# A change to a kernel

A Trainium2 kernel in raw Bass. Each change is traced through the code before it is run; then its result is given, and at the end why.

## The inputs

From the reference program:

~~~python
D_MODEL = 1024
BATCH = 1
SEQ = 512
DEPTH = 2
CHUNK = 64
D_MIX = D_MODEL
A_WIDTH = D_MIX // 4
A_HEADS = 4
A_HEAD_DIM = A_WIDTH // A_HEADS
A_BLOCK = 128
POOL_WINDOWS = (2, 4, 8, 16)
B_WIDTH = D_MIX // 4
B_GROUP_DIM = B_WIDTH // len(POOL_WINDOWS)
C_WIDTH = D_MIX - A_WIDTH - B_WIDTH
C_HEADS = 8
C_HEAD_DIM = C_WIDTH // C_HEADS
ROPE_BASE = 10000.0
IN_COLS = 2 * A_WIDTH + B_WIDTH + 4 * C_WIDTH
D_FF = ((8 * D_MODEL // 3 + 127) // 128) * 128
CONV_WIDTH = 3
EPS = 1e-6
DEPTH_2 = 1
D_RNN = D_MODEL // 2
RNN_BLOCKS = 8
RNN_BLOCK = D_RNN // RNN_BLOCKS
CONV_WIDTH_2 = 4
LRU_C = 8.0
N_HEADS = 8
HEAD_DIM = 64
N_KV = 2
REP = N_HEADS // N_KV
D_ATT = N_HEADS * HEAD_DIM
CMP_LEN = 32
CMP_STRIDE = 16
CMP_HIDDEN = 256
SLC_BLOCK = 64
SLC_TOPK = 16
WINDOW = 512
Q_BLOCK = 64
D_FF_2 = 4 * D_MODEL
NEG = -1e30
FORCED = 1e4
_drawn_inputs = setup_inputs
def setup_inputs(seed=0):
    out = dict(first_inputs(seed))
    for name, value in second_inputs(seed + 1).items():
        if name != "x":
            out[name + "_2"] = value
    return out
def setup_inputs(seed=0):
    import zlib
    import numpy as np
    out = dict(_drawn_inputs(seed))
    spreads = {}
    factors = {'a_vnorm_g': 5.748, 'lru_ba_2': 56.751, 'lru_bx_2': 25.725, 'cmp_pos_k_2': 8.0}
    for name, (base, spread) in spreads.items():
        noise = np.random.default_rng([zlib.crc32(name.encode()), seed]).standard_normal(out[name].shape)
        drawn = base * np.exp(spread * noise) if base else spread * noise
        out[name] = __import__('jax').numpy.asarray(drawn.astype(out[name].dtype))
    for name, factor in factors.items():
        out[name] = (out[name] * factor).astype(out[name].dtype)
    return out
~~~

## The kernel

This version passes the check below. Parts that the changes do not touch are left out, as marked.

~~~python
import numpy as np
import concourse.bass as bass
from concourse import mybir
from contextlib import ExitStack
F32 = mybir.dt.float32
F32R = mybir.dt.float32r
ALU = mybir.AluOpType
ACT = mybir.ActivationFunctionType
AX = mybir.AxisListType
P = 128
S = 512
D = 1024
KT = D // P
LAYERS = 2
NT = S // P
DFF = 2816
GRP = 2 * P
NG = DFF // GRP
DFF2 = 4096
NG2 = DFF2 // GRP
HD = 64
# ... lines 22 to 24 left out
SLABW = 2048
RING = 3
ADA_SLABS = 24
W_IN, W_OUT = 11, 4
MLP0 = W_IN + W_OUT
LAYER_SLABS = MLP0 + 3 * NG
B2 = LAYERS * LAYER_SLABS
RNN0 = B2 + 3
Q0 = RNN0 + 4
CMP0 = Q0 + 2
# ... lines 35 to 40 stand in the diff
PC_C = PC_FINAL + 8
PC_ADAB = PC_C + 8
# ... lines 43 to 46 left out
PC_RCONV = PC_POSTMLP + 8
PC_BA = PC_RCONV + 20
PC_BX = PC_BA + 4
PC_LAM = PC_BX + 4
# ... lines 51 to 74 left out
def constants():
# ... lines 76 to 91 left out
    half = HD // 2
# ... lines 93 to 102 left out
    for first in range(2):
# ... lines 104 to 118 left out
def build(nc, weights, ada, params, xin, wsT, bsb_in, bw_in, cst1, cst2, gatew, w2k, w2v_in, lruw, yout):
    ctx = ExitStack()
    with ctx:
# ... lines 122 to 130 left out
        def sem(name):
            return ctx.enter_context(nc.semaphore(name))
# ... lines 133 to 135 left out
        wh = keep("wh", [P, RING, SLABW], F32R)
        raw_at = top[0]
        raw = keep("raw", [P, RING, SLABW])
        wl = at("wl", [P, RING, SLABW], F32R, raw_at)
# ... lines 140 to 142 left out
        silu_c = keep("silu_c", [P, KT])
# ... lines 144 to 149 left out
        lru_c = keep("lru_c", [P, 6, 4])
# ... lines 151 to 169 left out
        sqb = at("sqb", [P, 2, S], F32, va_at)
# ... lines 171 to 191 left out
        adab = at("adab", [P, 8, GRP], F32, va_at + 8192)
# ... lines 193 to 244 left out
        ps = ctx.enter_context(nc.psum_tensor("ps", [P, 8, S], F32))
        def bank(b):
# ... lines 247 to 256 stand in the diff
        eps_set = sem("eps_set")
        silu_c_ready = sem("silu_c_ready")
        lru_exp = sem("lru_exp")
        lru_step = sem("lru_step")
# ... lines 261 to 265 left out
        nt_ready, nh_ready, nl_ready = sem("nt_ready"), sem("nh_ready"), sem("nl_ready")
# ... lines 267 to 282 left out
        half_done, mix_added = sem("half_done"), sem("mix_added")
        up_scaled = sem("up_scaled")
# ... lines 285 to 287 left out
        ada_loaded, ada_done, ada_evac = sem("ada_loaded"), sem("ada_done"), sem("ada_evac")
# ... lines 289 to 320 left out
        def past(eng, s, n):
            eng.wait_ge(s, n + 1)
        def col(i, n=1):
            return prm[:, i:i + n] if isinstance(i, int) else prm[:, bass.ds(i, n)]
        def cols(t, i, n):
            return t[:, i:i + n] if isinstance(i, int) else t[:, bass.ds(i, n)]
# ... lines 327 to 330 left out
        bsb_f = bsb[:, :, :].rearrange("p a b -> p (a b)")
# ... lines 332 to 337 stand in the diff
        def _(sp):
            def load(n, s):
                sp.wait_ge(slab_used, n + 1)
# ... lines 341 to 353 stand in the diff
            for n in range(SLABS // RING * RING, SLABS):
                load(n, n % RING)
            for i in range(KT):
                sp.wait_ge(x2_ready, KT + i + 1)
                sp.dma_start(yout[:, i, :], x[:, i, :]).then_inc(stored, 16)
            sp.wait_ge(stored, 16 * KT)
        @block.gpsimd
        def _(pool):
# ... lines 362 to 376 stand in the diff
                low(n, n % RING)
        @block.tensor
        def _(pe):
            pe.sem_inc(slab_used, RING)
            for s in tensor_counts:
                pe.sem_inc(s, 1)
            def product(out, w_hi, w_lo, m_hi, m_lo, start, stop):
# ... lines 384 to 395 stand in the diff
                    w = slice(kt * GRP + m * P, kt * GRP + m * P + P)
                    last = product(bank(b0 + m), wh[:, s, w], wl[:, s, w], xh[:, kt, :], xl[:, kt, :],
# ... lines 398 to 407 stand in the diff
                    for kt in range(KT):
                        w = slice(kt * GRP, (kt + 1) * GRP)
                        last = product(out, xh[:, kt, tok], xl[:, kt, tok], wh[:, s, w], wl[:, s, w], kt == 0, kt == KT - 1)
                last.then_inc(slab_used, 1)
# ... lines 412 to 420 left out
            def sum_added_tokens(nk, th, buf, added=std, b=7):
                pe.wait_ge(sq_added, th * (KT - 2) + (KT - 2))
# ... lines 423 to 428 left out
            def sum_added(nk, th, buf):
                pe.wait_ge(sq_added, th * (KT - 2) + (KT - 2))
# ... lines 431 to 433 left out
            def ada_part(a):
                past(pe, ada_summed, a + 1)
                past(pe, ada_evac, a)
                for m in range(2):
# ... lines 438 to 445 stand in the diff
                        pe.wait_ge(fm_evac, l * len(fm_slabs) + fm_slabs.index(c) + 1)
                    else:
                        pe.wait_ge(tm_evac, l * len(tm_slabs) + tm_slabs.index(c) + 1)
                for c in range(W_IN):
# ... lines 450 to 459 stand in the diff
                        pe.wait_ge(rstd_ready, l * 2 + 1)
# ... lines 461 to 494 left out
                with pe.Fori(0, 2) as it:
# ... lines 496 to 522 left out
                    pe.wait_ge(y_evac, l * 8 + it * 4 + 4)
                    pe.matmul(bank(2), head_mean, y_f[:, bass.ds(it * (2 * S), S)], start=True, stop=True).then_inc(mean_ready, 1)
                    ret_values(1, 1)
                    pe.wait_ge(gsq_ready, l * 4 + it + 1)
                    pe.matmul(bank(5), head_mean, ya_f[:, bass.ds(it * S, S)], start=True, stop=True).then_inc(var_ready, 1)
                past(pe, gv_ready, l * 4 + 2)
                for t in range(2):
# ... lines 530 to 536 stand in the diff
                    pe.wait_ge(gsq_ready, l * 4 + t + 3)
                    pe.matmul(bank(6 + t), head_mean, gsq[:, t, :], start=True, stop=True).then_inc(var_ready, 1)
                slab_fm(n0 + W_IN + 1, (W_IN + 1) % RING, bank0[1], kts=others, stop=False)
                for w in range(2):
                    slab_fm(n0 + W_IN + w, (W_IN + w) % RING, bank0[w], fresh=(mix_split, l * 8 + 4), kts=turned[:2], start=False,
                            stop=False)
                for w in range(2):
                    slab_fm(n0 + W_IN + w, (W_IN + w) % RING, bank0[w], fresh=(mix_split, l * 8 + 6), half=half_done,
# ... lines 545 to 557 stand in the diff
                    past(pe, ffn_added, l * 8 * NG + j * 8)
                    for o in range(KT):
                        if o >= 3:
                            past(pe, ffn_added, l * 8 * NG + j * 8 + o - 2)
                        for kt in range(2):
                            w = slice(kt * D + o * P, kt * D + o * P + P)
                            last = product(bank(4 + o % 3), wh[:, s, w], wl[:, s, w], ah[:, par, kt, :], al[:, par, kt, :],
                                           kt == 0, kt == 1)
                        last.then_inc(down_done if o < KT - 1 else slab_used, 1)
                up(0, n0 + MLP0, MLP0 % RING, fresh=(nl_ready, l * 2 * KT + KT))
                pe.wait_ge(std_ready, l * 2 + 2)
                ada_part(l * NG)
# ... lines 570 to 579 stand in the diff
            sum_added_tokens(5, 5, sqb2, added=rstd, b=6)
# ... lines 581 to 583 left out
            for c in range(CMP0 - B2):
# ... lines 585 to 623 left out
            for kv in range(2):
# ... lines 625 to 631 stand in the diff
                        ml = kkl[:, kv, :, 2 * a:2 * a + 16 * (CMPC - 1) + 1:16]
                        for m in range(2):
                            w = slice(a8 * GRP + m * P, a8 * GRP + m * P + P)
                            out = ps[:, 2 + 4 * kv + m, 0:2 * CMPC].rearrange("p (g c) -> p g c", g=2)
                            last = product(out, wh[:, s, w], wl[:, s, w], mh, ml, a == 0, a == 15)
                    last.then_inc(slab_used, 1)
# ... lines 638 to 735 left out
            def up2(g, n, s, fresh=None):
                past(pe, rl_ready, g * 2)
# ... lines 738 to 744 stand in the diff
                        past(pe, y2_added, g * 8 + o - 3)
                    for kt in range(2):
                        w = slice(kt * D + o * P, kt * D + o * P + P)
                        last = product(bank(2 + o % 4), wh[:, s, w], wl[:, s, w], ah2[:, par, kt, :], al2[:, par, kt, :],
                                       kt == 0, kt == 1)
                    last.then_inc(down2_done if o < KT - 1 else slab_used, 1)
# ... lines 751 to 760 left out
        def _(act):
# ... lines 762 to 765 left out
            def high(n, s, third):
                act.wait_ge(raw_loaded[s], third * 16 + 16)
                act.activation(wh[:, s, :], raw[:, s, :], ACT.Copy).then_inc(hi_made, 1)
            def used(n):
                act.wait_ge(slab_used, n + 1 + RING)
            def ahead(c, base, thirds):
                high(base + c + RING, (c + RING) % RING, thirds + (c + RING) // RING)
            def square(nk, i, buf, src, alone=None, th=None, gain=1.0):
                if i >= 2 and alone is not None:
                    act.wait_ge(sq_used, alone * KT + i - 1)
                elif i >= 2:
                    act.wait_ge(sq_added, th * (KT - 2) + max(1, i - 2))
                act.activation(buf[:, i % 2, :], src[:, i, :], ACT.Square, scale=gain).then_inc(sq_ready, 1)
            def root(th=None):
                if th is None:
                    act.wait_ge(sq_used, KT)
                else:
                    act.wait_ge(sum_done, th + 1)
                act.activation(std[:, :], bank(7), ACT.Sqrt, bias=eps[:, :], scale=1.0 / D).then_inc(std_ready, 1)
            def root_tokens(th):
                act.wait_ge(sum_done, th + 1)
                act.activation(inv_tok[:, 0, :], ps[:, 7, 0:NT], ACT.Sqrt, bias=eps[:, :], scale=1.0 / D).then_inc(std_ready, 1)
            def highs(sk, buf, shift):
                for i in range(KT):
                    act.wait_ge(nt_ready, (sk - 2 * LAYERS) * KT + i + 1)
                    act.activation(xh[:, i, :], buf[:, i % 2, :], ACT.Identity, bias=mod[:, shift + i:shift + i + 1])\
# ... lines 792 to 815 stand in the diff
                    for hh in range(2):
                        h = slice(HD * hh, HD * hh + HD)
                        act.activation(kpad[h, p, hh, :], k[h, 2 * it + p, :], ACT.Copy)
                    act.activation(vcur[:, p, :, :], vr[:, :, (2 * it + p) * P:(2 * it + p + 1) * P], ACT.Copy).then_inc(staged, 1)
                for c in range(W_IN):
                    used(n0 + c)
                    b0 = 2 * (c % 2)
# ... lines 823 to 837 left out
                    if c in (9, 10):
                        act.wait_ge(fm_evac, l * 7 + c - 3)
                        for i in (2 * (c - 9), 2 * (c - 9) + 1):
                            act.activation(sg[:, i, :], sg[:, i, :], ACT.Silu).then_inc(sg_ready, 1)
                    if c == 1:
# ... lines 843 to 845 left out
                        last.then_inc(vss_ready, 1)
# ... lines 847 to 852 stand in the diff
                        for p in range(2):
                            stage_pair(0, p)
                act.wait_ge(tables_loaded, 16 * 3)
                act.activation(bw_cur[:, :, :].rearrange("p a b -> p (a b)"), cols(bw_f, l * 256, 256), ACT.Copy).then_inc(bw_ready, 1)
                for g in range(4):
                    act.wait_ge(pool_ready, l * 4 + g + 1)
                    h = slice(HD * (g % 2), HD * (g % 2) + HD)
                    act.activation(pooled[h, g // 2, :], ps[h, g, :], ACT.Copy).then_inc(pooled_ready, 1)
                for j in range(2):
                    act.wait_ge(ya_ready, l * 2 + j + 1)
                    act.activation(xh[:, j, :], ya[:, j, :], ACT.Copy).then_inc(mix_hi, 1)
                for j in range(2):
                    act.wait_ge(yb_ready, l * 2 + j + 1)
                    act.activation(xh[:, 2 + j, :], bank(4 + j), ACT.Copy, scale=col(l * PC_LN + (PC_L + 10 + j))).then_inc(mix_hi, 1)
# ... lines 867 to 880 left out
                for turn, i in enumerate(turn_order):
# ... lines 882 to 886 left out
                    act.activation(xh[:, 4 + i, :], y[:, i, :], ACT.Copy).then_inc(mix_hi, 1)
# ... lines 888 to 907 stand in the diff
                    c = l * PC_CONVN + j * 16 + (PC_CONV + r * 4)
                    past(act, up_scaled, l * 4 * NG + j * 4 + r + 1)
                    act.activation(cv[:, r, :], upb[:, r, :], ACT.Identity, bias=col(c + 3), scale=col(c + 2)).then_inc(cv_init, 1)
                def mlp_step(j, base, thirds, c, par):
                    used(base + c)
# ... lines 913 to 916 left out
                    for r in range(2):
                        act.activation(cv[:, r, :], cv[:, r, :], ACT.Silu).then_inc(sil_ready, 1)
# ... lines 919 to 922 left out
                    for r in range(2):
                        past(act, a_ready, l * 2 * NG + j * 2 + r + 1)
                        act.activation(ah[:, par, r, :], ab[:, r, :], ACT.Copy).then_inc(ah_ready, 1)
                mlp_step(0, n0, n3, MLP0, 0)
                with act.Fori(0, (NG - 1) // 2) as it:
                    for v in range(2):
                        j = it * 2 + (1 + v)
                        base, thirds, c = n0 + it * 6, n3 + it * 2, MLP0 + 2 + 3 * v
                        ada_load(l * NG + j)
                        mlp_step(j, base, thirds, c, (1 + v) % 2)
                        used(base + c + 2)
# ... lines 934 to 940 stand in the diff
            for dst, src in ((t2[:, :], cst2), (gw[:, :, :], gatew), (w2kp[:, :, :, :], w2k), (w2v[:, :, :], w2v_in),
                             (lru[:, :, :, :], lruw)):
                act.dma_start(dst, src).then_inc(tables2_loaded, 16)
            for t in range(ADA_SLABS - LAYERS * NG):
                act.dma_start(adab_tail[:, t, :, :].rearrange("p k c -> p (k c)"), ada[LAYERS * NG + t, :, :]).then_inc(ada_loaded, 16)
            act.wait_ge(inv_step, 2)
            act.activation(inv_tok[:, 3, :], inv_tok[:, 2, :], ACT.Sqrt, bias=eps[:, :], scale=1.0 / D).then_inc(std_ready, 1)
            highs(4, nt2, shift=0)
            act.wait_ge(tables2_loaded, 16 * 5)
            act.activation(gwh[:, :, :], gw[:, :, :], ACT.Copy).then_inc(gwh_ready, 1)
# ... lines 951 to 954 left out
            for c in range(CMP0 - B2):
                n = B2 + c
                used(n)
                b0 = 2 * (c % 2)
                for m in range(2):
# ... lines 960 to 965 left out
                    elif c in (3, 4):
                        i = 2 * (c - 3) + m
                        act.activation(cx[:, i, :], bank(b0 + m), ACT.Identity, bias=col(PC_RCONV + 5 * i + 4),
                                       scale=col(PC_RCONV + 5 * i + 3)).then_inc(cx_init, 1)
# ... lines 970 to 1135 left out
            for i in range(KT):
                past(act, y2_added, 8 * NG2 - 8 + i + 1)
                square(8, i, sqb2, ymix, th=7)
            root_tokens(7)
        @block.vector
        def _(dve):
# ... lines 1142 to 1168 stand in the diff
                    ins = dve.tensor_tensor(into[:, :], buf[:, 0, :], buf[:, 1, :], ALU.add)
                else:
                    dve.wait_ge(sq_added, th * (KT - 2) + i - 1)
                    ins = dve.tensor_tensor(into[:, :], into[:, :], buf[:, i % 2, :], ALU.add)
                ins.then_inc(sq_added, 1)
            def inverse(nk):
                dve.wait_ge(std_ready, nk + 1)
                dve.reciprocal(rstd[:, :], std[:, :]).then_inc(rstd_ready, 1)
                dve.wait_ge(rstd_ready, nk + 1)
            def inverse_tokens(nk, k):
                dve.wait_ge(std_ready, nk + 1)
                dve.reciprocal(inv_tok[:, 1, :], inv_tok[:, 0, :]).then_inc(rstd_ready, 1)
# ... lines 1181 to 1183 left out
            def diagonals(row):
                dve.tensor_tensor(rstd[:, :].rearrange("p (i t) -> p i t", i=NT),
# ... lines 1186 to 1193 stand in the diff
            def normalise(sk, buf, gain, shift, by):
                def low(i):
                    dve.wait_ge(nh_ready, sk * KT + i + 1)
                    dve.scalar_tensor_tensor(xl[:, i, :], buf[:, i % 2, :], mod[:, shift + i:shift + i + 1],
                                             xh[:, i, :].bitcast(F32), ALU.add, ALU.subtract).then_inc(nl_ready, 1)
                for i in range(KT):
                    if i >= 2:
                        dve.wait_ge(nl_ready, sk * KT + i - 1)
                    dve.scalar_tensor_tensor(buf[:, i % 2, :], x[:, i, :], gain(i), by, ALU.mult, ALU.mult).then_inc(nt_ready, 1)
# ... lines 1203 to 1205 left out
            def ada_sum(a, buf, loaded):
                dve.wait_ge(ada_loaded, loaded * 16)
                past(dve, ada_done, a)
                for kt in range(KT):
                    if kt == 0:
                        ins = dve.tensor_scalar(ada_acc[:, :], buf[:, 0, :], silu_c[:, 0:1], None, ALU.mult)
                    else:
                        dve.wait_ge(ada_term, a * (KT - 1) + kt)
                        ins = dve.scalar_tensor_tensor(ada_acc[:, :], buf[:, kt, :], silu_c[:, kt:kt + 1], ada_acc[:, :],
                                                       ALU.mult, ALU.add)
                    ins.then_inc(ada_term if kt < KT - 1 else ada_summed, 1)
# ... lines 1217 to 1238 stand in the diff
                        dve.tensor_tensor(rtmp[:, i % 2, :], bank(4 + i % 4), sin, ALU.mult)
                        dve.tensor_tensor(t[:, i % 4, :], t[:, i % 4, :], cos, ALU.mult).then_inc(rope_part, 1)
# ... lines 1241 to 1260 stand in the diff
                        h = slice(HD * hh, HD * hh + HD)
                        o = ya[h, j, :].rearrange("p (i t) -> p i t", i=NT)
                        b = bsb_f[h, bass.ds(l * 256 + j * P, P)].rearrange("p (a t) -> p a t", a=1).broadcast_to((HD, NT, P))
                        dve.scalar_tensor_tensor(o, ps[h, 4:8, j * 256 + hh * P:j * 256 + hh * P + P],
                                                 prm[h, bass.ds(l * PC_LN + (PC_L + 8 + j), 1)], b, ALU.mult, ALU.add).then_inc(ya_part, 1)
# ... lines 1266 to 1269 left out
                for j in range(2):
                    dve.wait_ge(mix_hi, l * 8 + j + 1)
                    dve.tensor_tensor(xl[:, j, :], ya[:, j, :], xh[:, j, :].bitcast(F32), ALU.subtract).then_inc(mix_split, 1)
# ... lines 1273 to 1311 left out
                for half in range(2):
                    turns = [(2 * half + t, turn_order[2 * half + t], (gsq if half else ya)[:, t, :]) for t in range(2)]
                    for turn, i, dev in turns[:2 * half]:
# ... lines 1315 to 1317 left out
                        dve.reciprocal(dev, dev).then_inc(gr_ready, 1)
# ... lines 1319 to 1324 left out
                        dve.wait_ge(yn_ready, l * 4 + turn + 1)
                        dve.tensor_tensor(y[:, i, :], y[:, i, :], sg[:, i, :], ALU.mult).then_inc(gm_ready, 1)
# ... lines 1327 to 1345 stand in the diff
                        dve.wait_ge(slab_used, n + (r // 2 + 1 + RING))
                    dve.tensor_tensor(upb[:, r, :], bank(r), rstd[:, :], ALU.mult).then_inc(up_scaled, 1)
# ... lines 1348 to 1388 left out
                with dve.Fori(0, (NG - 1) // 2) as it:
                    for v in range(2):
                        j = it * 2 + (1 + v)
                        n = n0 + it * 6 + (MLP0 + 2 + 3 * v)
                        def values_part(o):
                            if o < 2:
                                conv_middle(j, 2 + o)
                            elif o < 4:
                                conv_first(j, o)
                            elif o < 6:
# ... lines 1399 to 1417 stand in the diff
            for n, (scale, g) in enumerate(((8, PC_PREMIX), (16, PC_POSTMIX), (32, PC_PREMLP))):
                fold(n, scale, g)
            dve.wait_ge(gains_ready, 1)
            dve.tensor_tensor(gains[:, 0, :], gains[:, 0, :], col(PC_FINAL, KT), ALU.mult).then_inc(gains_ready, 1)
# ... lines 1422 to 1424 left out
            dve.reciprocal(inv_tok[:, 1, :], inv_tok[:, 0, :]).then_inc(rstd_ready, 1)
# ... lines 1426 to 1431 left out
            dve.reciprocal(inv_tok[:, 4, :], inv_tok[:, 3, :]).then_inc(rstd_ready, 1)
# ... lines 1433 to 1438 left out
            normalise(4, nt2, lambda i: gains[:, 0, i:i + 1], shift=0, by=bank(6))
# ... lines 1440 to 1445 stand in the diff
                ada_sum(LAYERS * NG + t, adab_tail[:, t, :, :], ADA_SLABS)
# ... lines 1447 to 1619 left out
                    def activation(o):
                        if o in (1, 2):
                            relu_square(it * 3 + (1 + v), o - 1)
                        if o in (3, 4):
                            relu_low(it * 3 + (1 + v), (1 + v) % 3, o - 3)
# ... lines 1625 to 1636 left out
def kernel(**inputs):
# ... lines 1638 to 1682 left out
    ada = np.stack([slab8(a["ada_w_2"][0][:, i * GRP:(i + 1) * GRP]) for i in range(ADA_SLABS)])
# ... lines 1684 to 1734 left out
~~~

## The check

Each version is built for the chip and then run in the instruction-level simulator with its race detector on. The run must end, and the outputs must be finite and agree with the reference within bounds. A version can fail by a data race, a semaphore race, a deadlock, NaN or inf, wrong values, a read of memory that it has not written, or a refusal by the build. The simulator fills memory that was never written with NaN and refuses most reads of bytes that still belong to an earlier tile.

## Change 1, to the kernel above

~~~diff
--- before.py
+++ after.py
@@ -35,6 +35,7 @@
 WO2 = CMP0 + 4
 FF0 = WO2 + 4
 SLABS = FF0 + 2 * NG2
+OWN = B2 + RING
 PC_L, PC_LN = 0, 24
 PC_CONV, PC_CONVN = 48, 16 * NG
 PC_FINAL = PC_CONV + LAYERS * PC_CONVN
@@ -247,10 +248,12 @@
             return ps[:, b, :]
         raw_loaded = [sem(f"raw_loaded{s}") for s in range(RING)]
         hi_made = sem("hi_made")
-        hi_copied = sem("hi_copied")
         slab_split = sem("slab_split")
+        late_split = sem("late_split")
+        first_loaded, first_hi, first_split = sem("first_loaded"), sem("first_hi"), sem("first_split")
+        xh_used = sem("xh_used")
         slab_used = sem("slab_used")
-        x_loaded = [sem(f"x_loaded{i}") for i in range(2)]
+        x_loaded = [sem(f"x_loaded{i}") for i in range(3)]
         params_loaded, keep1_loaded = sem("params_loaded"), sem("keep1_loaded")
         ws_loaded = sem("ws_loaded")
         tables_loaded = sem("tables_loaded")
@@ -332,6 +335,7 @@
         ws_f = ws[:, :, :].rearrange("p a b -> p (a b)")
         bw_f = bw[:, :, :].rearrange("p a b -> p (a b)")
         turn_order = (0, 2, 1, 3)
+        mix_bank = (2, 0, 2, 4)
         soffs = [0, 512, 896, 1152]
         sbank = [(0, 0), (1, 0), (2, 0), (1, 384)]
         @block.sync
@@ -341,13 +345,16 @@
                 sp.dma_start(raw[:, s, :], cols_dram(n)).then_inc(raw_loaded[s], 16)
             def cols_dram(n):
                 return weights[n, :, :] if isinstance(n, int) else weights[bass.ds(n, 1), :, :].rearrange("a p c -> p (a c)")
-            load(0, 0)
+            half = SLABW // 2
+            sp.wait_ge(slab_used, 1)
+            sp.dma_start(raw[:, 0, 0:half], weights[0, :, 0:half]).then_inc(first_loaded, 16)
             for i in range(2):
-                f = slice(i * KT // 2, (i + 1) * KT // 2)
-                sp.dma_start(x[:, f, :], xin[:, f, :]).then_inc(x_loaded[i], 16)
+                sp.dma_start(x[:, 2 * i:2 * i + 2, :], xin[:, 2 * i:2 * i + 2, :]).then_inc(x_loaded[i], 16)
+            sp.dma_start(raw[:, 0, half:SLABW], weights[0, :, half:SLABW]).then_inc(raw_loaded[0], 16)
+            sp.dma_start(x[:, 4:KT, :], xin[:, 4:KT, :]).then_inc(x_loaded[2], 16)
             load(1, 1)
+            load(2, 2)
             sp.dma_start(ws[:, :, :], wsT).then_inc(ws_loaded, 16)
-            load(2, 2)
             with sp.Fori(1, SLABS // RING) as i:
                 for s in range(RING):
                     load(i * RING + s, s)
@@ -362,15 +369,8 @@
             pool.memset(kpad[:, :, :, :], 0.0).then_inc(kpad_zero, 1)
             def low(n, s):
                 pool.wait_ge(hi_made, n + 1)
-                pool.tensor_tensor(wl[:, s, :], raw[:, s, :], wh[:, s, :].bitcast(F32), ALU.subtract).then_inc(slab_split, 1)
-            low(0, 0)
-            pool.wait_ge(raw_loaded[1], 16)
-            pool.tensor_copy(wh[:, 1, :], raw[:, 1, :]).then_inc(hi_copied, 1)
-            pool.wait_ge(hi_copied, 1)
-            pool.sem_inc(hi_made, 1)
-            low(1, 1)
-            low(2, 2)
-            with pool.Fori(1, SLABS // RING) as i:
+                pool.tensor_tensor(wl[:, s, :], raw[:, s, :], wh[:, s, :].bitcast(F32), ALU.subtract).then_inc(late_split, 1)
+            with pool.Fori(OWN // RING, SLABS // RING) as i:
                 for s in range(RING):
                     low(i * RING + s, s)
             for n in range(SLABS // RING * RING, SLABS):
@@ -384,12 +384,21 @@
                 pe.matmul(out, w_hi, m_hi, start=start, stop=False)
                 pe.matmul(out, w_hi, m_lo, start=False, stop=False)
                 return pe.matmul(out, w_lo, m_hi, start=False, stop=stop)
-            def slab_fm(n, s, b0, fresh=None, half=None, kts=tuple(range(KT)), start=True, stop=True):
-                pe.wait_ge(slab_split, n + 1)
+            def split(n):
+                if isinstance(n, int) and n < OWN:
+                    return slab_split, n + 1
+                return late_split, n + (1 - OWN)
+            def slab_fm(n, s, b0, fresh=None, half=None, kts=tuple(range(KT)), start=True, stop=True, first=False, free=None, ready=None):
+                if not first:
+                    pe.wait_ge(*(ready or split(n)))
                 order = [(m, i) for m in range(2) for i in range(len(kts))]
-                if fresh is not None:
+                if fresh is not None or free is not None:
                     order.sort(key=lambda o: o[1])
                 for m, i in order:
+                    if first and m == 0 and i == 0:
+                        pe.wait_ge(first_split, 1)
+                    if first and m == 0 and i == KT // 2:
+                        pe.wait_ge(*split(n))
                     if fresh is not None and m == 0:
                         pe.wait_ge(fresh[0], fresh[1] + i + 1)
                     kt = kts[i]
@@ -398,10 +407,12 @@
                                    start and i == 0, stop and i == len(kts) - 1)
                     if half is not None and m == 0 and i == len(kts) - 1:
                         last.then_inc(half, 1)
+                    elif free is not None and m == 1 and i < len(kts) - 1:
+                        last.then_inc(free, 1)
                 if stop:
                     last.then_inc(slab_used, 1)
             def slab_tm(n, s, b0):
-                pe.wait_ge(slab_split, n + 1)
+                pe.wait_ge(*split(n))
                 for i in range(NT):
                     out = ps[:, b0 + i // 2, (i % 2) * GRP:(i % 2 + 1) * GRP]
                     tok = slice(i * P, (i + 1) * P)
@@ -438,8 +449,7 @@
                     last = pe.matmul(ps[:, 7, m:m + 1], ada_acc[:, m * P:(m + 1) * P], ones[:, 0:1], start=True, stop=True)
                 last.then_inc(ada_done, 1)
             fm_slabs, tm_slabs = (0, 3, 4, 5, 6, 9, 10), (1, 2, 7, 8)
-            pe.wait_ge(keep1_loaded, 16)
-            with pe.Fori(0, LAYERS) as l:
+            for l in range(LAYERS):
                 n0 = l * LAYER_SLABS
                 def evacuated(c):
                     if c in fm_slabs:
@@ -450,10 +460,13 @@
                     if c >= 2:
                         evacuated(c - 2)
                     if c in fm_slabs:
-                        slab_fm(n0 + c, c % RING, 2 * (c % 2), fresh=(nl_ready, l * 2 * KT) if c == 0 else None)
+                        slab_fm(n0 + c, c % RING, 2 * (c % 2), fresh=(nl_ready, l * 2 * KT) if c == 0 else None,
+                                first=c == 0 and l == 0)
                     else:
                         slab_tm(n0 + c, c % RING, 2 * (c % 2))
                     if c == 0:
+                        if l == 0:
+                            pe.wait_ge(keep1_loaded, 16)
                         past(pe, ada_evac, l * NG)
                         sum_added(l * 2, l * 2, sqb)
                     if c == 1:
@@ -530,7 +543,7 @@
                     pe.wait_ge(y_evac, l * 8 + 4 * t + 6)
                     pe.matmul(bank(4 + t), head_mean, y[:, 2 * t + 1, :], start=True, stop=True).then_inc(mean_ready, 1)
                 others, turned = (0, 1, 2, 3), tuple(4 + i for i in turn_order)
-                bank0 = [2 * ((W_IN + w) % 2) for w in range(W_OUT)]
+                bank0 = mix_bank
                 pe.wait_ge(mix_split, l * 8 + 4)
                 slab_fm(n0 + W_IN, W_IN % RING, bank0[0], kts=others, stop=False)
                 for t in range(2):
@@ -545,13 +558,14 @@
                             kts=turned[2:], start=False)
                 for w in range(2, W_OUT):
                     pe.wait_ge(mix_added, l * KT + 2 * (w - 1))
-                    slab_fm(n0 + W_IN + w, (W_IN + w) % RING, bank0[w], half=half_done)
+                    slab_fm(n0 + W_IN + w, (W_IN + w) % RING, bank0[w], half=half_done, free=xh_used if w == W_OUT - 1 else None)
                 def up(j, n, s, fresh=None):
-                    past(pe, up_scaled, l * 4 * NG + j * 4)
-                    slab_fm(n, s, 0, fresh)
+                    past(pe, up_scaled, l * 4 * NG + j * 4 - 2 if fresh is None else l * 4 * NG)
+                    slab_fm(n, s, 0, fresh, ready=(slab_split, n + 1))
                     if fresh is not None:
                         sum_added(l * 2 + 1, l * 2 + 1, sqb)
-                    slab_fm(n + 1, (s + 1) % RING, 2)
+                    past(pe, up_scaled, l * 4 * NG + j * 4)
+                    slab_fm(n + 1, (s + 1) % RING, 2, ready=(slab_split, n + 2))
                 def down(j, par, n, s):
                     past(pe, act_split, l * 2 * NG + j * 2 + 2)
                     pe.wait_ge(slab_split, n + 1)
@@ -570,10 +584,10 @@
                 with pe.Fori(0, (NG - 1) // 2) as it:
                     for v in range(2):
                         j = it * 2 + (1 + v)
-                        n = n0 + it * 6 + (MLP0 + 2 + 3 * v)
+                        n = it * 6 + (n0 + MLP0 + 2 + 3 * v)
                         up(j, n, (MLP0 + 2) % RING)
                         down(it * 2 + v, v, n + 2, (MLP0 + 4) % RING)
-                        ada_part(l * NG + j)
+                        ada_part(j + l * NG)
                 down(NG - 1, 0, n0 + (LAYER_SLABS - 1), (LAYER_SLABS - 1) % RING)
             past(pe, ada_evac, LAYERS * NG)
             sum_added_tokens(4, 4, sqb)
@@ -625,7 +639,7 @@
                 for part in range(2):
                     n = CMP0 + 2 * kv + part
                     s = n % RING
-                    pe.wait_ge(slab_split, n + 1)
+                    pe.wait_ge(*split(n))
                     for a8 in range(8):
                         a = part * 8 + a8
                         mh = kkh[:, kv, :, 2 * a:2 * a + 16 * (CMPC - 1) + 1:16]
@@ -738,7 +752,7 @@
                 slab_fm(n, s, 0, fresh)
             def down2(g, par, n, s):
                 past(pe, act2_split, g * 2 + 2)
-                pe.wait_ge(slab_split, n + 1)
+                pe.wait_ge(*split(n))
                 past(pe, y2_added, g * 8)
                 for o in range(KT):
                     if o >= 4:
@@ -792,24 +806,27 @@
                        .then_inc(nh_ready, 1)
             def high_x(i, gain):
                 act.activation(xh[:, i, :], x[:, i, :], ACT.Copy, scale=gain).then_inc(nh_ready, 1)
+            half = SLABW // 2
+            act.wait_ge(first_loaded, 16)
+            act.activation(wh[:, 0, 0:half], raw[:, 0, 0:half], ACT.Copy).then_inc(first_hi, 1)
             act.wait_ge(params_loaded, 16)
-            act.activation(silu_c[:, :], col(PC_C, KT), ACT.Silu).then_inc(silu_c_ready, 1)
-            act.wait_ge(lru_step, 1)
-            act.activation(lru_c[:, 1, :], lru_c[:, 0, :], ACT.Exp, scale=-1.0).then_inc(lru_exp, 1)
-            act.wait_ge(eps_set, 1)
-            high(0, 0, 0)
             for i in range(KT):
-                if i % (KT // 2) == 0:
-                    act.wait_ge(x_loaded[i // (KT // 2)], 16)
+                if i in (0, 2, 4):
+                    act.wait_ge(x_loaded[i // 2], 16)
+                if i == 4:
+                    act.wait_ge(raw_loaded[0], 16)
+                    act.activation(wh[:, 0, half:SLABW], raw[:, 0, half:SLABW], ACT.Copy).then_inc(hi_made, 1)
+                high_x(i, col(PC_L + i))
+            high(1, 1, 0)
+            for i in range(KT):
                 square(0, i, sqb, x, th=0)
             for dst, src in ((t1[:, :], cst1[:, C1_KEEP:C1_N]), (bsb[:, :, :], bsb_in), (bw[:, :, :], bw_in)):
                 act.dma_start(dst, src).then_inc(tables_loaded, 16)
-            with act.Fori(0, LAYERS) as l:
+            for l in range(LAYERS):
                 n0 = l * LAYER_SLABS
                 n3 = l * (LAYER_SLABS // RING)
-                for i in range(KT):
-                    high_x(i, col(l * PC_LN + (PC_L + i)))
                 high(n0 + 2, 2, n3)
+                act.wait_ge(eps_set, 1)
                 root(th=l * 2)
                 def stage_pair(it, p):
                     act.wait_ge(pv_done, l * 8 + (it * 4 + 2 * p + 1))
@@ -847,6 +864,10 @@
                         act.wait_ge(vss_ready, l + 1)
                         act.activation(vss[:, 1, :], vss[:, 0, :], ACT.Sqrt, bias=eps[:, :], scale=1.0 / GRP).then_inc(vstd_ready, 1)
                     ahead(c, n0, n3)
+                    if c == 3 and l == 0:
+                        act.activation(silu_c[:, :], col(PC_C, KT), ACT.Silu).then_inc(silu_c_ready, 1)
+                        act.wait_ge(lru_step, 1)
+                        act.activation(lru_c[:, 1, :], lru_c[:, 0, :], ACT.Exp, scale=-1.0).then_inc(lru_exp, 1)
                     if c == 9:
                         act.wait_ge(kpad_zero, 1)
                         act.wait_ge(rope_done, l * 8 + 8)
@@ -888,20 +909,28 @@
                 def ada_load(a):
                     past(act, ada_summed, a)
                     act.dma_start(adab[:, :, :].rearrange("p k c -> p (k c)"),
-                                  ada[bass.ds(a, 1), :, :].rearrange("a p c -> p (a c)")).then_inc(ada_loaded, 16)
+                                  ada[a, :, :] if isinstance(a, int) else ada[bass.ds(a, 1), :, :].rearrange("a p c -> p (a c)")).then_inc(ada_loaded, 16)
                 ada_load(l * NG)
-                for i in range(KT):
-                    if i == KT - 1:
+                def turned_x(t):
+                    if t < KT - 1:
+                        act.wait_ge(xh_used, l * (KT - 1) + t + 1)
+                    else:
                         used(n0 + MLP0 - 1)
-                        for t in range(2):
-                            high_x(t, col(l * PC_LN + (PC_L + 16 + t)))
-                    act.wait_ge(mix_added, l * KT + i + 1)
-                    square(l * 2 + 1, i, sqb, x, th=l * 2 + 1)
-                    if i % 2 and i < KT - 1:
-                        used(n0 + W_IN + i // 2)
-                        ahead(W_IN + i // 2, n0, n3)
-                for t in range(2, KT):
                     high_x(t, col(l * PC_LN + (PC_L + 16 + t)))
+                for w in range(W_OUT):
+                    if w == W_OUT - 1:
+                        for t in range(3, KT):
+                            act.wait_ge(mix_added, l * KT + t + 1)
+                            turned_x(t)
+                    for i in (2 * w, 2 * w + 1):
+                        act.wait_ge(mix_added, l * KT + i + 1)
+                        square(l * 2 + 1, i, sqb, x, th=l * 2 + 1)
+                    if w == W_OUT - 2:
+                        for t in range(3):
+                            turned_x(t)
+                    if w < W_OUT - 1:
+                        used(n0 + W_IN + w)
+                        ahead(W_IN + w, n0, n3)
                 ahead(MLP0 - 1, n0, n3)
                 root(th=l * 2 + 1)
                 def conv_tap(r, j):
@@ -934,7 +963,13 @@
                         ahead(c + 2, base, thirds)
                 for i in range(KT):
                     past(act, ffn_added, l * 8 * NG + (8 * NG - 8 + i + 1))
-                    square(l * 2 + 2, i, sqb, x, th=l * 2 + 2)
+                    if l == 0:
+                        high_x(i, col(PC_LN + (PC_L + i)))
+                    else:
+                        square(l * 2 + 2, i, sqb, x, th=l * 2 + 2)
+                if l == 0:
+                    for i in range(KT):
+                        square(l * 2 + 2, i, sqb, x, th=l * 2 + 2)
             for i in range(KT):
                 square(5, i, sqb2, x, th=5, gain=col(PC_FINAL + i))
             root_tokens(4)
@@ -1142,27 +1177,26 @@
             for s in vector_counts:
                 dve.sem_inc(s, 1)
             dve.memset(eps[:, :], EPS).then_inc(eps_set, 1)
-            dve.wait_ge(params_loaded, 16)
-            dve.wait_ge(silu_c_ready, 1)
-            lam = col(PC_LAM, 4)
-            step = [0]
-            def lru_op(ins):
-                step[0] += 1
-                ins.then_inc(lru_step, 1)
-                dve.wait_ge(lru_step, step[0])
-            lru_op(dve.scalar_tensor_tensor(lru_c[:, 0, :], lam, -1.0, lam, ALU.mult, ALU.max))
-            dve.wait_ge(lru_exp, 1)
-            lru_op(dve.tensor_scalar(lru_c[:, 2, :], lru_c[:, 1, :], 2.0, None, ALU.add))
-            lru_op(dve.reciprocal(lru_c[:, 2, :], lru_c[:, 2, :]))
-            lru_op(dve.tensor_tensor(lru_c[:, 3, :], lru_c[:, 1, :], lru_c[:, 2, :], ALU.mult))
-            lru_op(dve.tensor_tensor(lru_c[:, 4, :], lru_c[:, 3, :], lru_c[:, 3, :], ALU.mult))
-            lru_op(dve.tensor_scalar(lru_c[:, 5, :], lru_c[:, 4, :], 1.0 / 15, None, ALU.mult))
-            for odd in (13, 11, 9, 7, 5, 3):
-                lru_op(dve.scalar_tensor_tensor(lru_c[:, 5, :], lru_c[:, 5, :], 1.0 / odd, lru_c[:, 4, :], ALU.add, ALU.mult))
-            lru_op(dve.scalar_tensor_tensor(lru_c[:, 3, :], lru_c[:, 5, :], 1.0, lru_c[:, 3, :], ALU.add, ALU.mult))
-            lru_op(dve.tensor_scalar(lru_c[:, 2, :], lam, 0.0, 4.0, ALU.min, ALU.mult))
-            lru_op(dve.scalar_tensor_tensor(lru_c[:, 5, :], lru_c[:, 3, :], -8.0, lru_c[:, 2, :], ALU.mult, ALU.add))
-            dve.tensor_scalar(lru_c[:, 4, :], lru_c[:, 5, :], 2.0, None, ALU.mult).then_inc(lru_step, 1)
+            def lru_constants():
+                lam = col(PC_LAM, 4)
+                step = [0]
+                def lru_op(ins):
+                    step[0] += 1
+                    ins.then_inc(lru_step, 1)
+                    dve.wait_ge(lru_step, step[0])
+                lru_op(dve.scalar_tensor_tensor(lru_c[:, 0, :], lam, -1.0, lam, ALU.mult, ALU.max))
+                dve.wait_ge(lru_exp, 1)
+                lru_op(dve.tensor_scalar(lru_c[:, 2, :], lru_c[:, 1, :], 2.0, None, ALU.add))
+                lru_op(dve.reciprocal(lru_c[:, 2, :], lru_c[:, 2, :]))
+                lru_op(dve.tensor_tensor(lru_c[:, 3, :], lru_c[:, 1, :], lru_c[:, 2, :], ALU.mult))
+                lru_op(dve.tensor_tensor(lru_c[:, 4, :], lru_c[:, 3, :], lru_c[:, 3, :], ALU.mult))
+                lru_op(dve.tensor_scalar(lru_c[:, 5, :], lru_c[:, 4, :], 1.0 / 15, None, ALU.mult))
+                for odd in (13, 11, 9, 7, 5, 3):
+                    lru_op(dve.scalar_tensor_tensor(lru_c[:, 5, :], lru_c[:, 5, :], 1.0 / odd, lru_c[:, 4, :], ALU.add, ALU.mult))
+                lru_op(dve.scalar_tensor_tensor(lru_c[:, 3, :], lru_c[:, 5, :], 1.0, lru_c[:, 3, :], ALU.add, ALU.mult))
+                lru_op(dve.tensor_scalar(lru_c[:, 2, :], lam, 0.0, 4.0, ALU.min, ALU.mult))
+                lru_op(dve.scalar_tensor_tensor(lru_c[:, 5, :], lru_c[:, 3, :], -8.0, lru_c[:, 2, :], ALU.mult, ALU.add))
+                dve.tensor_scalar(lru_c[:, 4, :], lru_c[:, 5, :], 2.0, None, ALU.mult).then_inc(lru_step, 1)
             def add_square(nk, th, i, buf, into=std):
                 dve.wait_ge(sq_ready, nk * KT + i + 1)
                 if i == 1:
@@ -1186,8 +1220,8 @@
                                   ident.rearrange("p (a t) -> p a t", a=1).broadcast_to((P, NT, P)),
                                   inv_tok[:, row, :].rearrange("p (i a) -> p i a", a=1).broadcast_to((P, NT, P)),
                                   ALU.mult).then_inc(diag_ready, 1)
-            def low_x(sk, gain):
-                for i in range(KT):
+            def low_x(sk, gain, tiles=tuple(range(KT))):
+                for i in tiles:
                     dve.wait_ge(nh_ready, sk * KT + i + 1)
                     dve.scalar_tensor_tensor(xl[:, i, :], x[:, i, :], gain(i), xh[:, i, :].bitcast(F32), ALU.mult, ALU.subtract)\
                        .then_inc(nl_ready, 1)
@@ -1217,22 +1251,38 @@
             def ada_out(a):
                 past(dve, ada_done, a + 1)
                 dve.tensor_tensor(cols(mod, a * 2, 2), ps[:, 7, 0:2], col(a * 2 + PC_ADAB, 2), ALU.add).then_inc(ada_evac, 1)
+            def low_slab(n, s):
+                dve.wait_ge(hi_made, n + 1)
+                dve.tensor_tensor(wl[:, s, :], raw[:, s, :], wh[:, s, :].bitcast(F32), ALU.subtract).then_inc(slab_split, 1)
+            half = SLABW // 2
+            dve.wait_ge(first_hi, 1)
+            dve.tensor_tensor(wl[:, 0, 0:half], raw[:, 0, 0:half], wh[:, 0, 0:half].bitcast(F32), ALU.subtract).then_inc(first_split, 1)
+            low_x(0, lambda i: col(PC_L + i), range(4))
+            dve.wait_ge(hi_made, 1)
+            dve.tensor_tensor(wl[:, 0, half:SLABW], raw[:, 0, half:SLABW], wh[:, 0, half:SLABW].bitcast(F32), ALU.subtract)\
+               .then_inc(slab_split, 1)
+            low_x(0, lambda i: col(PC_L + i), range(4, KT))
+            low_slab(1, 1)
             for i in range(1, KT - 1):
                 add_square(0, 0, i, sqb)
+            low_slab(2, 2)
             dve.wait_ge(ws_loaded, 16)
             dve.memset(ws[HD:P, :, 0:HD], 0.0).then_inc(ws_masked, 1)
-            with dve.Fori(0, LAYERS) as l:
+            for l in range(LAYERS):
                 n0 = l * LAYER_SLABS
-                low_x(l * 2, lambda i: col(l * PC_LN + (PC_L + i)))
                 inverse(l * 2)
+                def ahead(c):
+                    low_slab(n0 + c + RING, (c + RING) % RING)
                 def evacuate(c, dst, i0):
                     dve.wait_ge(slab_used, n0 + (c + 1 + RING))
                     for m in range(2):
                         last = dve.tensor_tensor(dst[:, i0 + m, :], bank(2 * (c % 2) + m), rstd[:, :], ALU.mult)
                     last.then_inc(fm_evac, 1)
-                def rope(i0):
+                def rope(i0, between):
                     t = k if i0 else q
                     for i in range(i0, i0 + 4):
+                        if i == i0 + 3:
+                            ahead(between)
                         dve.wait_ge(rot_ready, l * 8 + i + 1)
                         if i >= 2:
                             dve.wait_ge(rope_done, l * 8 + i - 1)
@@ -1241,20 +1291,31 @@
                         dve.wait_ge(rope_part, l * 8 + i + 1)
                         dve.tensor_tensor(t[:, i % 4, :], t[:, i % 4, :], rtmp[:, i % 2, :], ALU.add).then_inc(rope_done, 1)
                 evacuate(0, u, 0)
+                ahead(0)
                 dve.wait_ge(vstd_ready, l + 1)
                 dve.reciprocal(vss[:, 2, :], vss[:, 1, :]).then_inc(vr_ready, 1)
                 dve.wait_ge(vr_ready, l + 1)
                 for i in range(NT):
                     last = dve.tensor_scalar(va[:, i, :], va[:, i, :], vss[:, 2, i:i + 1], None, ALU.mult)
                 last.then_inc(va_ready, 1)
+                ahead(1)
+                ahead(2)
                 evacuate(3, q, 0)
+                if l == 0:
+                    lru_constants()
+                ahead(3)
                 evacuate(4, q, 2)
+                ahead(4)
                 evacuate(5, k, 0)
-                rope(0)
+                rope(0, 5)
                 evacuate(6, k, 2)
-                rope(4)
+                ahead(6)
+                rope(4, 7)
+                ahead(8)
                 evacuate(9, sg, 0)
+                ahead(9)
                 evacuate(10, sg, 2)
+                ahead(10)
                 dve.wait_ge(sv_ready, l + 1)
                 for j in range(2):
                     for hh in range(2):
@@ -1327,19 +1388,37 @@
                     for turn, i, dev in turns:
                         dve.wait_ge(mix_hi, l * 8 + turn + 5)
                         dve.tensor_tensor(xl[:, 4 + i, :], y[:, i, :], xh[:, 4 + i, :].bitcast(F32), ALU.subtract).then_inc(mix_split, 1)
-                for i in range(KT):
+                def add_mixed(i):
                     w = i // 2
-                    if i == KT - 1:
-                        add_square(l * 2 + 1, l * 2 + 1, i - 1, sqb)
                     if i % 2 == 0:
                         dve.wait_ge(half_done, l * W_OUT + w + 1)
                     else:
                         dve.wait_ge(slab_used, l * LAYER_SLABS + (W_IN + w + 1 + RING))
-                    dve.tensor_tensor(x[:, i, :], x[:, i, :], bank(2 * ((W_IN + w) % 2) + i % 2), ALU.add).then_inc(mix_added, 1)
-                    if 2 <= i < KT - 1:
-                        add_square(l * 2 + 1, l * 2 + 1, i - 1, sqb)
-                low_x(l * 2 + 1, lambda i: col(l * PC_LN + (PC_L + 16 + i)))
+                    dve.tensor_tensor(x[:, i, :], x[:, i, :], bank(mix_bank[w] + i % 2), ALU.add).then_inc(mix_added, 1)
+                def square_sum(i):
+                    add_square(l * 2 + 1, l * 2 + 1, i, sqb)
+                def turned_low(tiles):
+                    low_x(l * 2 + 1, lambda i: col(l * PC_LN + (PC_L + 16 + i)), tiles)
+                for i in range(4):
+                    add_mixed(i)
+                square_sum(1)
+                dve.wait_ge(silu_c_ready, 1)
                 ada_sum(l * NG, adab, l * NG + 1)
+                ahead(W_IN)
+                square_sum(2)
+                add_mixed(4)
+                ahead(W_IN + 1)
+                square_sum(3)
+                add_mixed(5)
+                square_sum(4)
+                turned_low(range(6))
+                add_mixed(6)
+                add_mixed(7)
+                turned_low((6, 7))
+                square_sum(5)
+                square_sum(6)
+                ahead(W_IN + 2)
+                ahead(MLP0 - 1)
                 inverse(l * 2 + 1)
                 def scale_up(j, n, r):
                     if r % 2 == 0:
@@ -1399,19 +1478,31 @@
                                 gate(j, o - 4)
                             else:
                                 gate_low(j, (1 + v) % 2, o - 6)
+                        low_slab(n + 1, MLP0 % RING)
+                        ada_sum(l * NG + j, adab, l * NG + j + 1)
+                        low_slab(n + 2, (MLP0 + 1) % RING)
                         for r in range(2):
                             scale_up(j, n, r)
                         each(conv_middle, j, (0, 1))
                         each(conv_first, j, (0, 1))
-                        ada_sum(l * NG + j, adab, l * NG + j + 1)
+                        low_slab(n + 3, (MLP0 + 2) % RING)
                         for r in range(2, 4):
                             scale_up(j, n, r)
                         add_down(it * 2 + v, n + 2, values_part)
                         ada_out(l * NG + j)
                 def next_norm(o):
-                    if o >= 2:
+                    if l == 0:
+                        low_x(2, lambda i: col(PC_LN + (PC_L + i)), (o,))
+                    elif o >= 2:
                         add_square(l * 2 + 2, l * 2 + 2, o - 1, sqb)
+                    if o == 5:
+                        low_slab(n0 + LAYER_SLABS + 1, (LAYER_SLABS + 1) % RING)
+                low_slab(n0 + LAYER_SLABS, LAYER_SLABS % RING)
                 add_down(NG - 1, n0 + (LAYER_SLABS - 1), next_norm)
+                if l == 0:
+                    for i in range(1, KT - 1):
+                        add_square(l * 2 + 2, l * 2 + 2, i, sqb)
+                    low_slab(n0 + LAYER_SLABS + 2, (LAYER_SLABS + 2) % RING)
             past(dve, ada_evac, LAYERS * NG)
             def fold(n, scale, g):
                 dve.scalar_tensor_tensor(gains[:, n, :], mod[:, scale:scale + KT], 1.0, col(g, KT), ALU.add, ALU.mult).then_inc(gains_ready, 1)
@@ -1440,6 +1531,7 @@
             diagonals(1)
             dve.wait_ge(gwh_ready, 1)
             dve.tensor_tensor(gwl[:, :, :], gw[:, :, :], gwh[:, :, :].bitcast(F32), ALU.subtract).then_inc(gw_split, 1)
+            low_slab(B2 + 2, (B2 + 2) % RING)
             dve.wait_ge(spread_done, 2)
             dve.tensor_scalar(std[:, :], bank(6), 1.0, None, ALU.mult).then_inc(inv_step, 1)
             for t in range(ADA_SLABS - LAYERS * NG):
~~~

### Trace

1. The hunks, in order.
   - OWN = B2 + RING is added.
   - `hi_copied` goes. `late_split`, `first_loaded`, `first_hi`, `first_split`, `xh_used` and a third `x_loaded` come.
   - `mix_bank` = (2, 0, 2, 4).
   - SP loads slab 0 in halves and x in three parts.
   - Pool lowers only slabs from OWN on, counting `late_split`.
   - PE gets `split(n)`, `first`, `free`, `ready`; the layer loop becomes a Python loop; output slab 3 goes to banks 4 and 5; `up` waits separately per bank pair.
   - ACT makes slab 0 in halves, moves `silu_c` and the LRU exponent to c == 3, interleaves `high_x` with the squares, and makes layer 1's `xh` before its squares.
   - DVE takes over `wl` (`low_slab`), the `lru_constants` function, a new mix order, an earlier `ada_sum`, and `low_x(2)` inside `next_norm`.

2. Slab numbering. Constants: NG = 11, MLP0 = 15, LAYER_SLABS = 48, B2 = 96, OWN = 99. DVE order in layer 0: slabs 0, 1, 2, then `ahead(0)`..`ahead(10)` give 3..13, `ahead(W_IN)` 14, then 15, 16, 17. In the loop, n = 17 gives 18, 19, 20; the last trip n = 44 gives 45, 46, 47; then 48, 49 at o == 5, and 50. Layer 1 repeats to 97, and `low_slab(B2 + 2)` gives 98. So `slab_split` reaches 99 in slab order. Pool starts at 99 // 3 = 33, slab 99, and `late_split, n + (1 - OWN)` is 1 there. The counts agree, with one incrementing engine each.

3. Slot reuse. `low_slab(n)` waits `hi_made, n + 1`; that follows `raw_loaded`, whose load waited `slab_used, n + 1` with RING pre-added, meaning slab n - 3 was consumed. So `wl` slot n % 3 is free. The next raw load into the slot waits for PE to use n, and PE waited for the split. All three buffers are closed by that chain.

4. Slab 0 in halves. `half` is 1024 columns, which is kt 0..3 at 256 each. PE waits `first_split` at (m 0, i 0) and `split(0)` at i == KT // 2 = 4; `fresh` makes the order kt-major, so both m of kt 4 come later. `raw_loaded[0]` gets 16 from the second half, so third 1 still means 32. ACT waits `x_loaded` 0, 1, 2 at i 0, 2, 4, matching tiles 0:2, 2:4, 4:8. DVE lost `wait_ge(params_loaded, 16)`: does it read `prm` too early? `low_x` waits `nh_ready`, incremented by ACT after its own `params_loaded` wait, so the bytes are there.

5. Starting order. ACT: high(1), squares, high(2), `eps_set`, root. DVE: low_slab(1), adds 1..6, low_slab(2). Square 7 needs `sq_added` 5, which DVE reaches without slab 2. High(2) then releases DVE. No cycle.

6. LRU constants. At c == 3 ACT does `ahead(3)`, Silu, then waits `lru_step` 1. DVE after `evacuate(3)` issues the first `lru_op`, then waits `lru_exp`. ACT's ahead needs only slab 3 used and the raw load. The exchange completes, and DVE then reaches its own `ahead(3)`. `ada_sum` now follows an explicit `wait_ge(silu_c_ready, 1)`.

7. The input slabs. Could `rope(4, 7)` stall by asking for slab 10 before finishing i = 7? Slab 10's high needs slab 7 used; PE's slab 7 needs split 7 (`ahead(4)`, earlier) and evacuation of 5 (earlier). ACT's `rope_done` wait at c == 9 comes after `ahead(9)`, and DVE's `ahead(8)` needs only c = 8. The exact place of the rotation matmuls is left out; nothing printed closes a cycle. At c = 10 ACT waits `fm_evac` 7, which `evacuate(10)` gives before DVE's `ahead(10)`.

8. The mix, hand-run.
   - DVE adds 0..3 and sums square 1. ACT has squares 0, 1, then `used(11)` and high 14, so `ahead(W_IN)` ends.
   - Square 2 needs `sq_added` 1. Squares 2, 3 then high 15, so `ahead(12)` ends. Square 4 needs 2 and square 5 needs 3, both given before `square_sum(4)`.
   - PE's w = 3 needs split 14 and `mix_added` 4, both given. It increments `xh_used` at m == 1 for i 0..6: 7 per layer, matching `l * (KT - 1) + t + 1`; tile 7 uses `used(n0 + MLP0 - 1)`.
   - `turned_low(range(6))` needs `mix_added` 6, given by `add_mixed(5)`. Then adds 6, 7, lows 6, 7, sums 5, 6; square 7 needs 5. ACT then makes highs for 16 and 17. No cycle.
   The `xh` overwrite follows the final `w_lo` product of that tile, and matmuls complete in program order, as the Trainium skill states for TensorE. `xl` follows through `nh_ready`.

9. Banks. w = 0 uses 2, 3; w = 1 uses 0, 1; w = 2 uses 2, 3 after `mix_added` 2; w = 3 uses 4, 5. Group-norm means stood in 4 and 5; w = 3 waits `mix_added` 4, after `mix_split`, whose values consumed those means. `up(0)` into 0, 1 waits `nl_ready`, later than adds 2, 3 on DVE; all eight tiles also cover adds 4..7 for banks 2..5. For j ≥ 1, banks 0, 1 wait for j * 4 - 2 scaled, exactly r = 0, 1 of j - 1; banks 2, 3 wait for all four. The Trainium skill's bank collision rule is met.

10. MLP loop. `ada_sum` precedes `scale_up`: ACT's `ada_load` for j is issued before `mlp_step(j)`, after work DVE has already finished, and `past(ada_done, a)` is met by the previous `ada_part`. `low_slab(n + 3)` needs ACT's high after slab n is used; n = 17 wants slab 20 while only r = 0, 1 are scaled. ACT's ahead position is in left-out lines 913 to 922; `used(base + c)` is the step's first wait, and no printed line puts a wait on r = 2, 3 before it.

11. Layer turn. `high_x(i)` waits `ffn_added` for i; `next_norm(o)` then waits `nh_ready` 16 + o + 1. Slab 50's high comes after the squares, and DVE sums them before `low_slab(50)`. All `up` reads of `xh` precede the last `down` on PE, so the overwrite is ordered. Layer 1 keeps the old squares. `low_slab(98)` depends on a left-out ACT high; its place after `gwh_ready` fits ACT's order of `highs`, then gwh.

12. Names and forms. `half` is reused by a DVE loop only after its slices; int `l` is handled by `cols` and the new `ada_load` form. The GpSimd subtract moves to VectorE on SBUF operands of equal partitions, which is legal. Semaphores grow by five.

13. Weighing: no fault follows from printed lines. The riskiest access is the early overwrite of `xh` by `turned_x`, closed by `act.wait_ge(xh_used, l * (KT - 1) + t + 1)`. The residual risk is a stall at `low_slab(n + 3)` or slab 98 through left-out lines. The forecast is a pass.

Verdict before the run: it passes the check (chance of passing: 75 in 100).

### Result

The version passed the check. It also gave the right result on a Trainium2 chip.

## Why change 1 passed

A near version failed with a data race:

~~~text
PsumBankConflict: PSUM bank conflict (core 0): DVE READ(ps) and the earlier PE WRITE(ps) both use PSUM bank 0, partitions 0-31, and nothing orders them: the earlier instruction is PE instruction #1051 and engine DVE is only synchronized with PE instructions through #1033.
Prior Instruction I-1429 :  PE Matmult out=[dt.float32@ps_set:[[4096, 128], [1, 512]]] in=[dt.float32r@xh_50_set+1024:[[4096, 128], [1, 512]], dt.float32r@wl_54_set+512:[[6144, 128], [1, 128]]] start_tensor_calc=False stop_tensor_calc=False tile_size=(128, 128) tile_position=(0, 0) 
[cut]
~~~

From that version to this one:

~~~diff
--- before.py
+++ after.py
@@ -336,4 +336,5 @@
         bw_f = bw[:, :, :].rearrange("p a b -> p (a b)")
         turn_order = (0, 2, 1, 3)
+        mix_bank = (2, 0, 2, 4)
         soffs = [0, 512, 896, 1152]
         sbank = [(0, 0), (1, 0), (2, 0), (1, 384)]
@@ -543,5 +544,5 @@
                     pe.matmul(bank(4 + t), head_mean, y[:, 2 * t + 1, :], start=True, stop=True).then_inc(mean_ready, 1)
                 others, turned = (0, 1, 2, 3), tuple(4 + i for i in turn_order)
-                bank0 = [2 * ((W_IN + w) % 2) for w in range(W_OUT)]
+                bank0 = mix_bank
                 pe.wait_ge(mix_split, l * 8 + 4)
                 slab_fm(n0 + W_IN, W_IN % RING, bank0[0], kts=others, stop=False)
@@ -1394,5 +1395,5 @@
                     else:
                         dve.wait_ge(slab_used, l * LAYER_SLABS + (W_IN + w + 1 + RING))
-                    dve.tensor_tensor(x[:, i, :], x[:, i, :], bank(2 * ((W_IN + w) % 2) + i % 2), ALU.add).then_inc(mix_added, 1)
+                    dve.tensor_tensor(x[:, i, :], x[:, i, :], bank(mix_bank[w] + i % 2), ALU.add).then_inc(mix_added, 1)
                 def square_sum(i):
                     add_square(l * 2 + 1, l * 2 + 1, i, sqb)
~~~

The easiest place to break is PSUM bank reuse at the end of the mixing output. DVE now issues `turned_low(range(6))` before `add_mixed(6)` and `add_mixed(7)`, so PE can start `up(0, ...)` on tiles 0 to 5 while the last output slab is still unread. `up` writes its first slab from bank 0.

`mix_bank = (2, 0, 2, 4)` puts that last slab in banks 4 and 5, and DVE reads `bank(mix_bank[w] + i % 2)`. Banks 0 and 1 then hold only w = 1, read by adds 2 and 3 before any `nl_ready` of this norm. Tiles 6 and 7 become ready only after adds 6 and 7, before PE can reach bank 4 again in `down`.

The near version used `2 * ((W_IN + w) % 2)`, which gives 2, 0, 2, 0, so w = 3 sat in banks 0 and 1. Its message shows an `xh` matmul at +1024 (tile 2) with `wl` at +512, slot 0, into bank 0: slab 15 of `up(0, ...)`. Counting matmuls, #1033 is likely the w = 3 `half_done` product, and 18 later is #1051: 3 for m 1, 12 for kt 0 and 1, 3 for kt 2, m 0. DVE's read for tile 6 is likely the other side. The message and the Trainium skill's PSUM page both give the rule: two engines on one bank and quadrant must be ordered.

The trace in hindsight. The forecast was right. Step 9 decided it: it lists w = 3 in banks 4 and 5, places `up(0)` after adds 2 and 3, and covers adds 4..7 by the eight `nl_ready` tiles. One detail of step 8 is misplaced: ACT makes the high of slab 16 at the end of its w = 2 turn, after tiles 0 to 2 and before `turned_x(3)`, and only slab 17's high follows square 7. It closes no cycle, since that high needs only slab 13 used and its raw load. 

Step 13 picked the `xh` overwrite as riskiest; the near run shows bank reuse was the live hazard, though step 9 had closed it. Steps 7, 10 and 11 rested partly on left-out lines: the rotation matmuls, the place of ACT's `ahead` inside `mlp_step`, and the high for slab 98. The pass shows that none of these stalls.

To carry over. When a consumer's readiness signal is split so that PE may start before the last PSUM results are read, list which banks that early work writes and check that no unread result sits there.
